# A change to a kernel

A Trainium2 kernel in raw Bass. Each change is traced through the code before it is run; then its result is given, and at the end why.

## The inputs

From the reference program:

~~~python
D_MODEL = 1024
BATCH = 1
SEQ = 128
DEPTH = 2
DEC_BATCH = 1
DEC_SEQ = 512
PAST_LEN = 128
GRID_W = 64
EPS = 1e-6
ML_HEADS = 4
ML_DIM = 64
ML_WIDTH = ML_HEADS * ML_DIM
ML_CHUNK = 128
CM_GROUPS = 4
CM_DIM = 64
CM_WIDTH = CM_GROUPS * CM_DIM
CM_CHUNK = 128
MLA_HEADS = 8
MLA_NOPE = 64
MLA_ROPE = 32
MLA_V = 64
MLA_Q_RANK = 256
MLA_KV_RANK = 256
MLA_WIDTH = MLA_HEADS * MLA_V
MLA_QBLOCK = 128
ROPE_AXIS = MLA_ROPE // 2
ROPE_THETA = 10000.0
MIX_WIDTH = ML_WIDTH + CM_WIDTH + MLA_WIDTH
IN_SPLITS = (ML_WIDTH, ML_WIDTH, ML_WIDTH, ML_WIDTH, ML_HEADS, ML_HEADS, ML_HEADS, ML_HEADS, CM_WIDTH, CM_WIDTH, MLA_Q_RANK, MLA_KV_RANK, MLA_ROPE)
IN_COLS = 4 * ML_WIDTH + 4 * ML_HEADS + 2 * CM_WIDTH + MLA_Q_RANK + MLA_KV_RANK + MLA_ROPE
PEER_HEADS = 8
PEER_NKEYS = 128
PEER_EXPERTS = PEER_NKEYS * PEER_NKEYS
PEER_DKEY = 256
PEER_TOPK = 16
PEER_TOKBLOCK = 128
kernel_name = 'hybrid_mlstm_sgu_mla_peer_diffusion_step'
~~~

The reference program's inputs, by name, type and shape:

~~~text
x_prompt: float32 [1, 128, 1024]
x_sample: float32 [1, 512, 1024]
c: float32 [1, 1024]
cache_mla_ckv: float32 [1, 2, 128, 256]
cache_mla_krope: float32 [1, 2, 128, 32]
state_mlstm_C: float32 [1, 2, 2, 4, 64, 64]
state_mlstm_n: float32 [1, 2, 2, 4, 64]
state_mlstm_m: float32 [1, 2, 2, 4]
c_ctx: float32 [1024]
norm1_g: float32 [2, 1024]
ada_w: float32 [2, 1024, 6144]
ada_b: float32 [2, 6144]
w_in: float32 [2, 1024, 2096]
mlstm_gate_b: float32 [2, 16]
cm_norm_g: float32 [2, 256]
cm_ws: float32 [2, 4, 128, 128]
cm_b: float32 [2, 4, 128]
mla_q_norm_g: float32 [2, 256]
mla_w_uq: float32 [2, 256, 768]
mla_kv_norm_g: float32 [2, 256]
mla_w_ukv: float32 [2, 256, 1024]
w_out: float32 [2, 1024, 1024]
norm2_g: float32 [2, 1024]
peer_w_q: float32 [2, 1024, 2048]
peer_subkeys: float32 [2, 2, 128, 128]
peer_u: float32 [2, 16384, 1024]
peer_v: float32 [2, 16384, 1024]
final_g: float32 [1024]
~~~

## The kernel

This version passes the check below. Parts that the changes do not touch are left out, as marked.

~~~python
import math
from contextlib import ExitStack
import numpy as np
import concourse.bass as bass
from concourse import mybir
F32 = mybir.dt.float32
F32R = mybir.dt.float32r
BF16 = mybir.dt.bfloat16
U32 = mybir.dt.uint32
ALU = mybir.AluOpType
ACT = mybir.ActivationFunctionType
AX = mybir.AxisListType
P = 128
# ... lines 14 to 19 stand in the diff
EPS = 1e-6
H = 4
HD = 64
AH = 8
ROPE = 32
QK = HD + ROPE
KT = NT + 1
# ... lines 27 to 33 left out
MASKED = -1e30
ROWS = 36
# ... lines 36 to 41 left out
PASSES = ((0, 0), (0, 1), (1, 0))
# ... lines 43 to 51 left out
    def sem(self, name):
        s = self.nc.alloc_semaphore(name)
        self.sems.append(s)
        return s
def chain_of(eng, sem):
    count = [0]
    def link(ins):
        count[0] += 1
        ins.then_inc(sem, 1)
        eng.wait_ge(sem, count[0])
    return link
def build_program(nc, a, o, upto=99):
    K = Kernel(nc, a, o)
    ctx = ExitStack()
    dbg = o.get("dbg")
    def sb(name, shape, dt=F32, stack=ctx):
        return stack.enter_context(nc.sbuf_tensor(name, shape, dt))
# ... lines 69 to 71 left out
    ident = sb("ident", [P, P])
# ... lines 73 to 78 left out
    ps = ctx.enter_context(nc.psum_tensor("ps", [P, 8, 512], F32))
    g_dram = nc.dram_tensor("g_dram", [2, 2, D], F32, kind="Internal").ap()
    gates_dram = nc.dram_tensor("gates_dram", [NB, P, NKEYS * GB], F32, kind="Internal").ap()
    def normalise(act, dve, pe, which, n, first=lambda: None):
        sh, sc = 2 * which, 2 * which + 1
        xn, places = n["x_n"], n["places"]
        def span(t):
            return slice(t * P, (t + 1) * P)
        if act is not None:
            def high(t):
                act.wait_ge(n["ta"], t + 1)
                act.wait_ge(n["td"], t + 1)
                act.activation(n["hi"][:, :, span(t)], n["whole"](t), ACT.Copy).then_inc(n["hs"], 1)
            act.activation(rstd[:, 0:NT], ss[:, 0:NT], ACT.Sqrt, bias=eps_col[:, 0:1], scale=1.0 / D).then_inc(n["rt"], 1)
# ... lines 93 to 107 left out
        if dve is not None:
# ... lines 109 to 111 left out
            def scaled(t):
                if t >= 2:
                    dve.wait_ge(n["tp"], t - 1)
                dve.tensor_scalar(xn[:, t % 2, :], x[:, t, :], rstd[:, t:t + 1], None,
                                  ALU.mult).then_inc(n["xn"], 1)
            def low(t):
                dve.wait_ge(n["hs"], t + 1)
                dve.tensor_tensor(n["lo"][:, :, span(t)], n["whole"](t), n["hi"][:, :, span(t)],
                                  ALU.subtract).then_inc(n["ls"], 1)
# ... lines 121 to 136 left out
        if pe is not None:
            for t in range(NT):
                pe.wait_ge(n["xn"], t + 1)
# ... lines 140 to 146 left out
    def squares(act, sem, done, t, junk):
        act.activation(junk, x[:, t, :], ACT.Square, accum_out=ss[:, t:t + 1]).then_inc(sem, 1)
        act.wait_ge(sem, done + 1)
# ... lines 150 to 171 left out
        for half in range(2):
# ... lines 173 to 194 left out
    def modulation_copies(act, m, rows, after=None):
        def copy(j):
# ... lines 197 to 201 left out
            act.activation(rows[:, j % 2, :], ps[0:2, j % 2, :], ACT.Copy).then_inc(m["copied"], 1)
# ... lines 203 to 225 left out
    with nc.Block() as block:
        @block.sync
        def _(sp):
            sp.dma_start(x[:, :, :], a["x"].rearrange("(t p) d -> p t d", p=P)).then_inc(load, 16)
            sp.dma_start(ident[:, :], a["ident"]).then_inc(load, 16)
            sp.dma_start(cT[:, :, :], a["cT"]).then_inc(load, 16)
            sp.wait_ge(load, 48)
        @block.vector
        def _(dve):
            dve.memset(eps_col[:, :], EPS).then_inc(pre, 1)
            dve.memset(one_col[:, :], 1.0).then_inc(pre, 1)
            dve.wait_ge(pre, 2)
        @block.scalar
        def _(act):
            act.wait_ge(load, 48)
            act.activation(cT[:, :, :], cT[:, :, :], ACT.Silu).then_inc(silu, 1)
            act.wait_ge(silu, 1)
# ... lines 243 to 252 left out
    s0 = ExitStack()
    n1_hi = sb("n1_hi", [P, KD, T], F32R, stack=s0)
# ... lines 255 to 268 stand in the diff
    mqT = sb("mqT", [P, 2, T], stack=s2)
    s3 = ExitStack()
    w_raw = sb("w_raw", [P, 2, KD, 256], stack=s3)
    w_hi = sb("w_hi", [P, 2, KD, 256], F32R, stack=s3)
    w_lo = sb("w_lo", [P, 2, KD, 256], F32R, stack=s3)
# ... lines 274 to 278 left out
    s4 = ExitStack()
# ... lines 280 to 285 left out
    r_u = sb("r_u", [ROWS, T], stack=s4)
    r_prev = sb("r_prev", [ROWS, NT], stack=s4)
    r_end = sb("r_end", [ROWS, NT], stack=s4)
    r_dec = sb("r_dec", [ROWS, NT], stack=s4)
    r_m = sb("r_m", [ROWS, 1], stack=s4)
# ... lines 291 to 297 stand in the diff
    wT = sb("wT", [P, 2, 512], stack=s4)
    swT = sb("swT", [P, 2, 512], stack=s4)
    kw = sb("kw", [P, 2, 256], stack=s4)
    nd = sb("nd", [P, H, HD + 1], stack=s4)
    dd = sb("dd", [P, 2, H], stack=s4)
    wsT = sb("wsT", [P, H, P], stack=s4)
    cmb = sb("cmb", [P, H], stack=s4)
    normg = sb("normg", [P, 3, 256], stack=s4)
    s4.close()
# ... lines 307 to 324 stand in the diff
    ring = [wring[:, i, :, :] for i in range(3)]
    with nc.Block() as block:
        @block.sync
        def _(sp):
            modulation_loads(sp, mod_sems, ring, xn[0:2, :, 0:512], a["ada_w"][DEPTH - 1], a["ada_bT"][DEPTH - 1],
                             lambda j: None)
        @block.tensor
        def _(pe):
            modulation_products(pe, mod_sems, ring, xn[0:2, :, 0:512])
        @block.scalar
        def _(act):
            for t in range(NT):
                squares(act, first_squares, t, t, gate2[:, 0, :])
            modulation_copies(act, mod_sems, xn[0:2, :, 0:512])
# ... lines 339 to 348 left out
    n1 = dict(tp=K.sem("n1_psum"), ta=K.sem("n1_act"), td=K.sem("n1_dve"), rt=K.sem("n1_root"),
              xn=K.sem("n1_xn"), mod=mod_final, x_n=xn, hs=K.sem("n1_hi_ready"), ls=K.sem("n1_lo_ready"), hi=n1_hi, lo=n1_lo,
# ... lines 351 to 354 left out
    def project(l):
        def done(c):
            return NT * (c + 1) if c < CMQ else NT * CMQ + 4 * (c - CMQ + 1)
        with nc.Block() as block:
            @block.sync
            def _(sp):
                sp.dma_start(normT[:, :, :], a["normT"][l]).then_inc(a_load, 16)
                for c in range(9):
                    if c >= 2:
                        sp.wait_ge(w_split, c - 1)
                    sp.dma_start(w_raw[:, c % 2, :, :], a["w_in"][l, c]).then_inc(w_slot[c % 2], 16)
                    if c == 3:
                        sp.wait_ge(n1["ls"], NT)
                        sp.dma_start(gate1[:, :, :], g_dram[0].partition_broadcast(P)).then_inc(g_load, 16)
                        sp.dma_start(gate2[:, :, :], g_dram[1].partition_broadcast(P)).then_inc(g_load, 16)
                        for g, to in enumerate((cqT, ckvT)):
                            sp.dma_start(to[:, :, 0:512], a["ada_g"][l, g].partition_broadcast(P)).then_inc(g_load, 16)
            @block.tensor
            def _(pe):
# ... lines 374 to 401 left out
            def _(act):
                def high_w(c):
# ... lines 404 to 407 left out
                    act.activation(w_hi[:, c % 2, :, :], w_raw[:, c % 2, :, :], ACT.Copy).then_inc(w_high, 1)
# ... lines 409 to 413 left out
                act.wait_ge(n1["xn"], NT)
                n = squared = 0
                for c in range(9):
                    for i in range(NT if c < CMQ else 4):
                        act.wait_ge(proj_psum, n + 1)
                        if c < CMQ:
                            act.activation(proj[:, i, c, :], ps[:, n % 4, 0:256], ACT.Copy).then_inc(proj_taken, 1)
                        else:
                            b, half = i // 2, i % 2
                            to, rows = (mqT, P) if c == CMQ else (smallT, QK)
                            act.activation(to[0:rows, b, half * HALF:(half + 1) * HALF], ps[0:rows, n % 4, 0:HALF],
                                           ACT.Copy).then_inc(proj_taken, 1)
                        n += 1
                        if c in (CV, CQ, CKV):
                            act.wait_ge(proj_taken, n)
                            at = 3 * i + (CV, CQ, CKV).index(c)
                            act.activation(xn[:, 0, 0:256], proj[:, i, c, :], ACT.Square, accum_out=ss[:, at:at + 1]).then_inc(sq15, 1)
# ... lines 431 to 438 left out
            def _(pool):
                for c in range(9):
                    pool.wait_ge(w_high, c + 1)
                    pool.tensor_tensor(w_lo[:, c % 2, :, :], w_raw[:, c % 2, :, :], w_hi[:, c % 2, :, :],
                                       ALU.subtract).then_inc(w_split, 1)
            @block.vector
            def _(dve):
                link = chain_of(dve, a_chain)
                dve.wait_ge(a_load, 16)
                for w in range(2):
                    for v in range(2):
                        dve.scalar_tensor_tensor(modT[:, 2 * w + 1, :, v], modT[:, 2 * w + 1, :, v], 1.0,
                                                 normT[:, w, :], ALU.add, ALU.mult).then_inc(mod_final, 1)
                dve.wait_ge(mod_final, 4)
                normalise(None, dve, None, 0, dict(n1, link=link))
                dve.wait_ge(g_load, 64)
                for gate, bias in ((gate1, cqT), (gate2, ckvT)):
                    both = gate[:, :, :].rearrange("p v (a b) -> p v a b", a=2)
# ... lines 457 to 462 stand in the diff
    kq_psum = K.sem("kq_psum")
    kq_taken = K.sem("kq_taken")
# ... lines 465 to 485 left out
    def mixers(l):
        with nc.Block() as block:
            @block.sync
            def _(sp):
# ... lines 490 to 502 stand in the diff
                sp.wait_ge(c_ready, 2 * 1)
# ... lines 504 to 509 stand in the diff
                    b = 2 * (t % 2)
                    if t >= 2:
                        pe.wait_ge(kq_taken, t - 1)
                    pe.transpose(ps[:, b, 0:P], proj[:, t, MK, 0:P], ident[:, :])
                    pe.transpose(ps[:, b, P:2 * P], proj[:, t, MK, P:2 * P], ident[:, :]).then_inc(kq_psum, 1)
                for t in range(NT):
                    pe.wait_ge(normed, t + 1)
                    if t >= 2:
                        pe.wait_ge(lat_taken, t - 1)
# ... lines 519 to 525 stand in the diff
                    for g in range(H):
                        ins = pe.matmul(ps[:, 6 + t % 2, g * HD:(g + 1) * HD], wsT[:, g, :],
                                        proj[:, t, CV, g * HD:(g + 1) * HD], start=True, stop=True)
# ... lines 529 to 545 left out
                def weights_and_scores(n):
                    t, d = tile(n), n % 2
                    span = slice(t * P, (t + 1) * P)
                    if n >= 2:
                        pe.wait_ge(w_exp, n - 1)
# ... lines 551 to 557 stand in the diff
                        pe.wait_ge(sw_ready, n)
                    for m in range(H):
                        hp, hh = m // 2, m % 2
                        part = slice(hp * HD, (hp + 1) * HD)
                        ins = pe.matmul(ps[:, 2 + hp, hh * P:(hh + 1) * P], mkT[part, hh, span], mqT[part, hh, span],
# ... lines 563 to 565 left out
                for n in range(2 * NT):
                    s, d, t = n // 2, n % 2, tile(n)
                    span = slice(t * P, (t + 1) * P)
# ... lines 569 to 598 left out
            def _(act):
# ... lines 600 to 602 left out
                for t in range(NT):
                    act.wait_ge(kq_psum, t + 1)
                    act.activation(mkT[:, :, t * P:(t + 1) * P], ps[:, 2 * (t % 2), 0:2 * P].rearrange("p (a b) -> p a b", a=2),
                                   ACT.Copy).then_inc(kq_taken, 1)
                act.wait_ge(nf_ready, 1)
# ... lines 608 to 614 stand in the diff
                    act.activation(cqT[:, :, t * P:(t + 1) * P], ps[:, 4 + t % 2, 0:2 * P].rearrange("p (a b) -> p a b", a=2), ACT.Copy)
                    act.activation(ckvT[:, :, kt * P:(kt + 1) * P],
                                   ps[:, 4 + t % 2, 2 * P:4 * P].rearrange("p (a b) -> p a b", a=2),
                                   ACT.Copy).then_inc(lat_taken, 1)
# ... lines 619 to 634 left out
            def _(dve):
# ... lines 636 to 645 left out
                link(dve.tensor_scalar(r_f[:, :], smallT[0:ROWS, 1, :], gate_b[:, 1:2], None, ALU.add))
                dve.scalar_tensor_tensor(r_e[:, :], r_f[:, :], -1.0, r_f[:, :], ALU.mult, ALU.min).then_inc(nf_ready, 1)
                turning = xn[HD:QK, 1, 0:NS * P]
                dve.tensor_copy(krT[HD:QK, 0:P], smallT[HD:QK, 0, 0:P])
# ... lines 650 to 656 stand in the diff
                    for i, c in enumerate((CV, CQ, CKV)):
                        ins = dve.scalar_tensor_tensor(proj[:, t, c, :], proj[:, t, c, :], rstd[:, 3 * t + i:3 * t + i + 1],
                                                       normg[:, i, :], ALU.mult, ALU.mult)
# ... lines 660 to 691 left out
                for t in range(NT):
                    dve.wait_ge(sgu_psum, t + 1)
                    for g in range(H):
                        span = slice(g * HD, (g + 1) * HD)
# ... lines 696 to 710 left out
                def weighted(n):
# ... lines 712 to 716 left out
                    dve.scalar_tensor_tensor(pair(swT[:, d, :]), ps[:, 2:4, 0:2 * P], HD ** -0.5, pair(wT[:, d, :]),
                                             ALU.mult, ALU.mult).then_inc(sw_ready, 1)
                    if s < NT - 1:
                        if n >= 2:
                            dve.wait_ge(c_psum, n - 1)
                        dve.scalar_tensor_tensor(heads(kw[:, d, :]), heads(proj[:, t, MK, :]), HD ** -0.5,
                                                 col(cols[:, R_WK * NT + t, 32 * d:32 * d + H], HD), ALU.mult,
                                                 ALU.mult).then_inc(kw_ready, 1)
                weighted(0)
                for n in range(2 * NT):
# ... lines 727 to 742 left out
                    if s < NT - 1:
                        dve.wait_ge(c_psum, n + 1)
                        to = 5 if s == 0 else s + 1
                        for m in range(H):
# ... lines 747 to 749 left out
                            ins = dve.scalar_tensor_tensor(cn[part, d, to, hh, :], cn[part, d, s, hh, :],
                                                           dec[part, d * H + h, t:t + 1],
                                                           ps[part, 7, hh * (HD + 1):(hh + 1) * (HD + 1)], ALU.mult, ALU.add)
                        ins.then_inc(c_ready, 1)
                link(dve.tensor_tensor(mixed[:, :, 0:256], mixed[:, :, 0:256], bwd[:, :, :], ALU.add))
                dve.wait_ge(sig_done, 1)
# ... lines 756 to 764 stand in the diff
    k_psum = K.sem("k_psum")
    k_act = K.sem("k_act")
# ... lines 767 to 772 left out
    pt_psum = K.sem("pt_psum")
    pt_taken = K.sem("pt_taken")
# ... lines 775 to 804 stand in the diff
                        pe.wait_ge(q_act, h - 1)
                        pe.wait_ge(q_dve, h - 1)
                    for k in range(2):
                        pe.matmul(ps[0:QK, b, :], wuq[:, k, h * QK:(h + 1) * QK], cqT[:, k, P:T], start=(k == 0), stop=(k == 1))
                    for k in range(2):
                        pe.matmul(ps[0:QK, b + 1, 0:P], wuq[:, k, h * QK:(h + 1) * QK], cqT[:, k, 0:P], start=(k == 0), stop=(k == 1))
                    for k in range(2):
                        ins = pe.matmul(ps[HD:QK, b + 2, :], wqs[:, k, h * ROPE:(h + 1) * ROPE], cqT[:, k, P:T],
                                        start=(k == 0), stop=(k == 1))
# ... lines 814 to 820 stand in the diff
                        pe.wait_ge(k_act, h - 1)
                    for k in range(2):
                        pe.matmul(ps[0:HD, b, :], wuk[:, k, h * HD:(h + 1) * HD], ckvT[:, k, 0:512], start=(k == 0), stop=(k == 1))
# ... lines 824 to 833 left out
                pe.wait_ge(k_act, AH)
                pe.wait_ge(v_dve, KT)
                pe.wait_ge(kr_ready, 1)
                def scores(n):
                    h, t = units[n]
                    lo, hi, _ = keys(t)
# ... lines 840 to 856 left out
                def attend(n):
                    h, t = units[n]
                    pe.wait_ge(pt_taken, n + 1)
                    if n >= 2:
                        pe.wait_ge(o_taken, n - 1)
# ... lines 862 to 872 left out
                        attend(n - 1)
                attend(len(units) - 1)
# ... lines 875 to 894 stand in the diff
                for h in range(AH):
                    b = 3 * (h % 2)
                    act.wait_ge(q_psum, h + 1)
                    act.activation(qT[0:HD, h, P:T], ps[0:HD, b, :], ACT.Copy)
                    act.activation(qT[:, h, 0:P], ps[0:QK, b + 1, 0:P], ACT.Copy).then_inc(q_act, 1)
                for h in range(AH):
# ... lines 901 to 903 left out
                    act.activation(kT[0:HD, h, 512:768], ps[0:HD, b + 1, 0:256], ACT.Copy).then_inc(k_act, 1)
                for n, (h, t) in enumerate(units):
                    lo, hi, _ = keys(t)
                    act.wait_ge(max_ready, n + 1)
                    if n >= 2:
                        act.wait_ge(pt_psum, n - 1)
# ... lines 910 to 924 stand in the diff
                for h in range(AH):
                    b = 3 * (h % 2)
                    dve.wait_ge(q_psum, h + 1)
                    link(dve.tensor_tensor(rot[HD:QK, 0, :], ps[HD:QK, b, :], cos_sin[HD:QK, 0, :], ALU.mult))
                    link(dve.tensor_tensor(rot[HD:QK, 1, :], ps[HD:QK, b + 2, :], cos_sin[HD:QK, 1, :], ALU.mult))
                    dve.tensor_tensor(qT[HD:QK, h, P:T], rot[HD:QK, 0, :], rot[HD:QK, 1, :], ALU.add).then_inc(q_dve, 1)
                    dve.wait_ge(q_dve, h + 1)
                dve.tensor_copy(kT[HD:QK, :, :], krT[HD:QK, :].unsqueeze(1).to_broadcast([ROPE, AH, KT * P])).then_inc(kr_ready, 1)
# ... lines 933 to 935 left out
                def maxima(n):
                    h, t = units[n]
                    lo, hi, _ = keys(t)
                    dve.wait_ge(s_psum, n + 1)
                    if n >= 4:
                        dve.wait_ge(o_taken, n - 3)
                    link(dve.tensor_reduce(amax[:, n % 4, 0:1],
                                           ps[:, 2 * (n % 2):2 * (n % 2) + 2, :].rearrange("p a b -> p (a b)")[:, 0:hi - lo], AX.X, ALU.max))
                    dve.tensor_scalar(amax[:, n % 4, 1:2], amax[:, n % 4, 0:1], -SCALE, None, ALU.mult).then_inc(max_ready, 1)
# ... lines 945 to 951 left out
                def finish(n):
# ... lines 953 to 956 left out
                    dve.tensor_scalar(mixed[:, t, 512 + h * HD:512 + (h + 1) * HD], ps[:, 6 + n % 2, 0:HD],
                                      amax[:, n % 4, 3:4], None, ALU.mult).then_inc(o_taken, 1)
                    dve.wait_ge(o_taken, n + 1)
                maxima(0)
                for n in range(len(units)):
                    if n + 1 < len(units):
                        maxima(n + 1)
                    turned(n)
# ... lines 965 to 979 stand in the diff
    s65 = ExitStack()
    slots = sb("slots", [P, 3, T], stack=s65)
    s7 = ExitStack()
    h2T = sb("h2T", [P, KD, T], stack=s7)
    xn2 = sb("xn2", [P, 2, D], stack=s7)
    wq = sb("wq", [P, 2, KD, 512], stack=s7)
# ... lines 986 to 1028 left out
    n2 = dict(tp=K.sem("n2_psum"), ta=K.sem("n2_act"), td=K.sem("n2_dve"), rt=K.sem("n2_root"),
              xn=K.sem("n2_xn"), x_n=xn2, hs=K.sem("hi_ready"), ls=K.sem("lo_ready"), hi=h_hi, lo=h_lo,
# ... lines 1031 to 1050 left out
    def retrieve(l):
        ring2 = [wq[:, 0, :, :], wq[:, 1, :, :], h2T[:, :, 0:512]]
        rows2 = xn2[0:2, :, 0:512]
        with nc.Block() as block:
            @block.sync
            def _(sp):
                sp.dma_start(skT[:, :, :], a["skT"][l]).then_inc(d_load, 16)
                sp.dma_start(iota16[:, :], a["iota16"]).then_inc(d_load, 16)
                for c in range(4):
                    if c >= 2:
                        sp.wait_ge(wq_split, 4 * (c - 1))
                    sp.dma_start(wq[:, c % 2, :, :], a["wq"][l, c]).then_inc(wq_slot[c % 2], 16)
                def slot_free(j):
                    if j < 2:
                        sp.wait_ge(wq_split, 12 + 4 * j)
                    else:
                        sp.wait_ge(hi_ready, NT)
                        sp.wait_ge(lo_ready, NT)
                modulation_loads(sp, mod_sems, ring2, rows2, a["ada_w"][l], a["ada_bT"][l], slot_free)
            @block.tensor
            def _(pe):
# ... lines 1072 to 1101 left out
                for t in range(NT):
# ... lines 1103 to 1109 left out
                    pe.transpose(ps[:, b, 2 * P:3 * P], best[:, t, :, :].rearrange("p h s -> p (h s)"), ident[:, :]).then_inc(slot_psum, 1)
            @block.scalar
            def _(act):
                def first():
                    for j in range(2):
                        act.wait_ge(wq_slot[0], 16)
                        act.activation(wq_hi[:, j, :, :], wq[:, 0, :, j * P:(j + 1) * P], ACT.Copy).then_inc(wq_high, 1)
                normalise(act, None, None, 1, n2)
                first()
                def high_wq(j):
# ... lines 1120 to 1123 left out
                    act.activation(wq_hi[:, j % 2, :, :], wq[:, j // 4 % 2, :, (j % 4) * P:(j % 4 + 1) * P],
                                   ACT.Copy).then_inc(wq_high, 1)
                for n in range(4 * RH):
# ... lines 1127 to 1132 left out
                    act.activation(pqT[:, j % 2, half * HALF:(half + 1) * HALF], ps[:, half, 0:HALF], ACT.Copy).then_inc(pq_taken, 1)
# ... lines 1134 to 1139 left out
                for t in range(NT):
                    act.wait_ge(slot_psum, t + 1)
                    act.activation(slots[:, :, t * P:(t + 1) * P], ps[:, 6 + t % 2, 0:3 * P].rearrange("p (a b) -> p a b", a=3),
                                   ACT.Copy).then_inc(slot_taken, 1)
            @block.vector
            def _(dve):
# ... lines 1146 to 1215 left out
                for u in range(2 * NT):
# ... lines 1217 to 1228 left out
                    dve.tensor_reduce(keysel[:, u // 2, u % 2, :], hot[:, u % 3, :, :], AX.X, ALU.add).then_inc(picked, 1)
            @block.gpsimd
            def _(pool):
                def low_wq(j):
                    pool.wait_ge(wq_high, j + 1)
                    pool.tensor_tensor(wq_lo[:, j % 2, :, :], wq[:, j // 4 % 2, :, (j % 4) * P:(j % 4 + 1) * P],
                                       wq_hi[:, j % 2, :, :], ALU.subtract).then_inc(wq_split, 1)
                for j in range(3):
                    low_wq(j)
                for h in range(RH):
                    for j in range(2 * h + 3, min(2 * h + 5, 2 * RH)):
                        low_wq(j)
                    pool.wait_ge(sc_taken, 2 * h + 2)
                    if h >= 2:
                        pool.wait_ge(cand_used, h - 1)
                    for i, ni, nj, at in STAIRS:
                        ins = pool.tensor_tensor(cand[:, h % 2, :, at:at + ni * nj].rearrange("p t (i j) -> p t i j", j=nj),
                                                 col(topv[:, :, h, 0, i:i + ni], nj),
                                                 topv[:, :, h, 1, 0:nj].unsqueeze(2).to_broadcast([P, NT, ni, nj]), ALU.add)
                    ins.then_inc(cand_ready, 1)
                for u in range(2 * NT):
                    t, half = u // 2, u % 2
                    pool.wait_ge(hot_ready, u + 1)
                    at = hot[:, u % 3, :, :].rearrange("p (h s) j -> p h s j", h=RH)
                    pool.tensor_tensor(at, at, topf[:, t, :, half, :].unsqueeze(2).to_broadcast([P, RH, TOP, TOP]),
                                       ALU.mult).then_inc(hot_times, 1)
# ... lines 1255 to 1265 left out
    def gate_matrices(l):
        quads = GB // 4
        turns = NB // 2
        with nc.Block() as block:
            @block.sync
            def _(sp):
                sp.dma_start(iota[:, :], a["iota"]).then_inc(e_load, 16)
                for j in range(2):
                    sp.dma_start(u_raw[:, j, :, :], a["u"][l, j]).then_inc(u_in[j], 16)
                with sp.Fori(0, turns) as i:
                    for b in range(2):
                        sp.wait_ge(gm_taken, i * (2 * quads) + (b + 1) * quads + 8)
                        sp.dma_start(gates_dram[i * 2 + b], gmat[:, 1 - b, :, :].rearrange("p a b -> p (a b)")).then_inc(gm_stored[b], 16)
                sp.wait_ge(gm_stored[0], 16 * turns + 16)
            @block.vector
            def _(dve):
                dve.wait_ge(e_load, 16)
                dve.sem_inc(staged, 1)
                with dve.Fori(0, turns) as i:
                    dve.tensor_copy(stage[:, :, :], slots[:, :, bass.ds(i * (2 * GB), 2 * GB)]).then_inc(staged, 1)
                    dve.wait_ge(staged, i + 2)
                    for q in range(2 * quads):
                        s = q % HOTS
                        dve.wait_ge(hots_used, i * (2 * quads) + q + 1)
                        for r in range(4):
                            n = q * 4 + r
                            if r == 0:
                                dve.tensor_scalar(hot2[:, s, r, :], iota[:, :], stage[:, 1, n:n + 1], None, ALU.is_equal)
                            ins = dve.tensor_scalar(hot1[:, s, r, :], iota[:, :], stage[:, 0, n:n + 1], stage[:, 2, n:n + 1],
                                                    ALU.is_equal, ALU.mult)
                        ins.then_inc(hots_ready, 1)
                    dve.wait_ge(hots_ready, i * (2 * quads) + 2 * quads)
                    dve.wait_ge(hots_pool, i * (2 * quads) + 2 * quads)
                    dve.wait_ge(hots_act, i * (2 * quads) + 2 * quads)
            @block.gpsimd
            def _(pool):
                pool.wait_ge(e_load, 16)
                with pool.Fori(0, turns) as i:
                    pool.wait_ge(staged, i + 2)
                    for q in range(2 * quads):
                        pool.wait_ge(hots_used, i * (2 * quads) + q + 1)
                        pool.sem_inc(pool_quads, 1)
                        for r in range(1, 3):
                            n = q * 4 + r
                            ins = pool.tensor_scalar(hot2[:, q % HOTS, r, :], iota[:, :], stage[:, 1, n:n + 1], None, ALU.is_equal)
                        ins.then_inc(hots_pool, 1)
            @block.tensor
            def _(pe):
                pe.sem_inc(hots_used, HOTS)
                with pe.Fori(0, turns) as i:
                    for q in range(2 * quads):
                        s = q % HOTS
                        pe.wait_ge(hots_ready, i * (2 * quads) + q + 1)
                        pe.wait_ge(hots_pool, i * (2 * quads) + q + 1)
                        pe.wait_ge(hots_act, i * (2 * quads) + q + 1)
                        pe.wait_ge(gm_taken, i * (2 * quads) + q + 1)
                        for r in range(4):
                            ins = pe.matmul(ps[:, q % 8, r * P:(r + 1) * P], hot2[:, s, r, :], hot1[:, s, r, :], start=True, stop=True)
                        ins.then_inc(hots_used, 1)
            @block.scalar
            def _(act):
# ... lines 1327 to 1330 left out
                with act.Fori(0, turns) as i:
                    def gather(n):
# ... lines 1333 to 1336 left out
                        act.activation(gmat[:, 1 - b, :, q * 4:(q + 1) * 4], ps[:, n % 8, :].rearrange("p (t k) -> p k t", t=4),
                                       ACT.Copy).then_inc(gm_taken, 1)
# ... lines 1339 to 1366 left out
    def experts(l):
        with nc.Block() as block:
            @block.sync
            def _(sp):
# ... lines 1371 to 1395 left out
            def _(pe):
# ... lines 1397 to 1432 left out
            def _(act):
                def high_u(g, j):
                    act.wait_ge(u_in[j % 2], g * (NG // 2 * 16) + j // 2 * 16 + 16)
                    act.wait_ge(hid_psum, g * NG + j + 1)
                    act.activation(u_hi[:, j % 2, :, :], u_raw[:, j % 2, :, :], ACT.Copy).then_inc(u_high, 1)
                def high_v(g, j):
                    act.wait_ge(v_in[j % 2], g * (NG // 2 * 16) + j // 2 * 16 + 16)
                    act.wait_ge(out_psum, g * UNITS + 2 * UNITS)
                    act.activation(v_hi[:, j, :], v_raw[:, j % 2, :], ACT.Copy).then_inc(v_high, 1)
                def group(g, p, first=False, last=False):
                    for j in range(NG):
# ... lines 1444 to 1454 left out
                        act.activation(a_hi[:, p, j, :].rearrange("p (a b) -> p a b", a=2), ps[:, b:b + 2, 0:HALF],
                                       ACT.Copy).then_inc(a_high, 1)
# ... lines 1457 to 1469 left out
            def _(pool):
                pool.sem_inc(u_split, 2)
                with pool.Fori(0, GROUPS) as g:
                    for j in range(NG):
                        pool.wait_ge(u_high, g * NG + j + 1)
                        pool.tensor_tensor(u_lo[:, j % 2, :, :], u_raw[:, j % 2, :, :], u_hi[:, j % 2, :, :],
                                           ALU.subtract).then_inc(u_split, 1)
            @block.vector
            def _(dve):
# ... lines 1479 to 1483 left out
                def low_v(g, j):
                    dve.wait_ge(v_high, g * NG + j + 1)
                    dve.tensor_tensor(v_lo[:, j, :], v_raw[:, j % 2, :], v_hi[:, j, :], ALU.subtract).then_inc(v_split, 1)
                def gate(g, p, first=False):
                    for j in range(NG):
# ... lines 1489 to 1498 left out
                        dve.tensor_tensor(a_lo[:, p, j, :].rearrange("p (a b) -> p a b", a=2), ps[:, b:b + 2, 0:HALF],
                                          a_hi[:, p, j, :].rearrange("p (a b) -> p a b", a=2), ALU.subtract).then_inc(a_ready, 1)
                def add(g, p, after=None):
                    for c in range(UNITS):
                        t, half = c // 2, c % 2
                        dve.wait_ge(out_psum, g * UNITS + c + 1 + 2 * UNITS)
                        span = slice(half * 512, (half + 1) * 512)
                        dve.tensor_tensor(y[:, t, span], ps[:, 4 + (2 * p + c) % 4, :], y[:, t, span], ALU.add).then_inc(y_added, 1)
# ... lines 1507 to 1519 left out
                def residual(t):
                    dve.wait_ge(y_added, (GROUPS - 1) * UNITS + 2 * t + 2 + 4)
# ... lines 1522 to 1528 stand in the diff
    f_load = K.nc.alloc_semaphore("f_load")
    f_sq = K.nc.alloc_semaphore("f_sq")
    f_norm = K.nc.alloc_semaphore("f_norm")
    f_out = K.nc.alloc_semaphore("f_out")
    with nc.Block() as block:
        @block.sync
        def _(sp):
            sp.dma_start(fg[:, :], a["final_g"].partition_broadcast(P)).then_inc(f_load, 16)
            for t in range(NT):
                sp.wait_ge(f_norm, t + 2)
                sp.dma_start(o["y"][t * P:(t + 1) * P, :], x[:, t, :]).then_inc(f_out, 16)
            sp.wait_ge(f_out, 16 * NT)
        @block.scalar
        def _(act):
            act.activation(rstd[:, 0:NT], ss[:, 0:NT], ACT.Sqrt, bias=eps_col[:, 0:1], scale=1.0 / D).then_inc(f_sq, 1)
        @block.vector
        def _(dve):
            dve.wait_ge(f_sq, 1)
            dve.wait_ge(f_load, 16)
            dve.reciprocal(rstd[:, 0:NT], rstd[:, 0:NT]).then_inc(f_norm, 1)
            dve.wait_ge(f_norm, 1)
            for t in range(NT):
                dve.scalar_tensor_tensor(x[:, t, :], x[:, t, :], rstd[:, t:t + 1], fg[:, :], ALU.mult,
                                         ALU.mult).then_inc(f_norm, 1)
ROPE_SWAP = np.r_[8:16, 0:8, 24:32, 16:24]
def constants():
    f = np.float32
    eye = np.eye(P, dtype=f)
    s, t = np.arange(P)[:, None], np.arange(P)[None, :]
    maskb = np.stack([np.where(s <= t, 0.0, MASKED), np.where(s >= t, 0.0, MASKED)], axis=1).astype(f)
    sel8 = np.zeros((ROWS, 8, P), f)
# ... lines 1560 to 1564 left out
    position = np.arange(NS * P)
    row, column = (position // grid_w).astype(f), (position % grid_w).astype(f)
    ang = np.concatenate([row[None] * freqs[:, None]] * 2 + [column[None] * freqs[:, None]] * 2).astype(f)
    sign = np.where(np.arange(ROPE) % axis < axis // 2, -1.0, 1.0).astype(f)[:, None]
# ... lines 1569 to 1575 stand in the diff
def blocks(w, width):
    n, d, c = w.shape
    return np.ascontiguousarray(w.reshape(n, d // P, P, c // width, width).transpose(0, 3, 2, 1, 4))
def lay_out(x_prompt, x_sample, c, cache_mla_ckv, cache_mla_krope, state_mlstm_C, state_mlstm_n, state_mlstm_m,
# ... lines 1580 to 1603 left out
    return {
# ... lines 1605 to 1612 left out
        "wsT": cm_ws.transpose(0, 3, 1, 2), "cmb": cm_b.transpose(0, 2, 1),
        "normg": np.stack([cm_norm_g, mla_q_norm_g, mla_kv_norm_g], axis=1),
        "cacheT": cache_mla_ckv[0].transpose(0, 2, 1).reshape(L, 2, P, P).transpose(0, 2, 1, 3),
# ... lines 1616 to 1622 stand in the diff
        "final_g": final_g,
        **constants(),
    }
OUTPUTS = {"y": (T, D), "ckv": (DEPTH, P, 256), "kr": (DEPTH, ROPE, P), "cn": (DEPTH, P, 2, 2, HD + 1),
# ... lines 1627 to 1642 left out
~~~

## The check

Each version is built for the chip and then run in the instruction-level simulator with its race detector on. The run must end, and the outputs must be finite and agree with the reference within bounds. A version can fail by a data race, a semaphore race, a deadlock, NaN or inf, wrong values, a read of memory that it has not written, or a refusal by the build. The simulator fills memory that was never written with NaN and refuses most reads of bytes that still belong to an earlier tile.

## Change 1, to the kernel above

~~~diff
--- before.py
+++ after.py
@@ -14,6 +14,7 @@
 D = 1024
 KD = D // P
 DEPTH = 2
+DEPTH_RUN = DEPTH
 NT = 5
 T = NT * P
 NS = 4
@@ -255,14 +256,17 @@
     n1_lo = sb("n1_lo", [P, KD, T], F32R, stack=s0)
     s0.close()
     s1 = ExitStack()
-    hT = sb("hT", [P, KD, T], stack=s1)
+    wuq = sb("wuq", [P, 2, AH * QK], stack=s1)
+    wqs = sb("wqs", [P, 2, AH * ROPE], stack=s1)
+    wuk = sb("wuk", [P, 2, 512], stack=s1)
+    wuv = sb("wuv", [P, 2, 512], stack=s1)
     mixed = sb("mixed", [P, NT, D], stack=s1)
+    cos_sin = sb("cos_sin", [QK, 2, NS * P], stack=s1)
     xn = sb("xn", [P, 2, D], stack=s1)
     gate1 = sb("gate1", [P, 2, D], stack=s1)
     cqT = sb("cqT", [P, 2, T], stack=s1)
     ckvT = sb("ckvT", [P, 2, KT * P], stack=s1)
     krT = sb("krT", [QK, KT * P], stack=s1)
-    cos_sin = sb("cos_sin", [QK, 2, NS * P], stack=s1)
     s2 = ExitStack()
     proj = sb("proj", [P, NT, 7, 256], stack=s2)
     smallT = sb("smallT", [QK, 2, T], stack=s2)
@@ -291,7 +295,8 @@
     gate_b = sb("gate_b", [ROWS, 2], stack=s4)
     m0 = sb("m0", [ROWS, 1], stack=s4)
     sel8 = sb("sel8", [ROWS, 8, P], stack=s4)
-    maskb = sb("maskb", [P, 2, P], stack=s4)
+    maskb = sb("maskb", [P, 2, P], BF16, stack=s4)
+    ident_b = sb("ident_b", [P, P], BF16, stack=s4)
     cols = sb("cols", [P, 4 * NT, ROWS], stack=s4)
     dec = sb("dec", [P, 8, NT], stack=s4)
     cn = sb("cn", [P, 2, 6, 2, HD + 1], stack=s4)
@@ -307,18 +312,20 @@
     s2.close()
     s5 = ExitStack()
     qT = sb("qT", [QK, AH, T], stack=s5)
-    kT = sb("kT", [P, AH, KT * P], stack=s5)
+    kT = sb("kT", [QK, AH, KT * P], stack=s5)
     val = sb("val", [P, KT, 512], stack=s5)
     prob = sb("prob", [P, 2, T], stack=s5)
     probT = sb("probT", [P, 2, T], stack=s5)
-    wuq = sb("wuq", [P, 2, AH * QK], stack=s5)
-    wqs = sb("wqs", [P, 2, AH * ROPE], stack=s5)
-    wuk = sb("wuk", [P, 2, 512], stack=s5)
-    wuv = sb("wuv", [P, 2, 512], stack=s5)
     rot = sb("rot", [QK, 2, 512], stack=s5)
     amax = sb("amax", [P, 4, 4], stack=s5)
-    wout = sb("wout", [P, KD, 512], stack=s5)
+    wout = sb("wout", [P, 2, KD, 256], stack=s5)
     s5.close()
+    s55 = ExitStack()
+    mix_hi = sb("mix_hi", [P, KD, T], F32R, stack=s55)
+    mix_lo = sb("mix_lo", [P, KD, T], F32R, stack=s55)
+    wout_hi = sb("wout_hi", [P, 2, KD, 256], F32R, stack=s55)
+    wout_lo = sb("wout_lo", [P, 2, KD, 256], F32R, stack=s55)
+    s55.close()
     s1.close()
     mod_sems = modulation_sems("mod", K.sem)
     first_squares = K.nc.alloc_semaphore("first_squares")
@@ -457,6 +464,7 @@
                     dve.tensor_tensor(both, both, bias[:, :, 0:512].unsqueeze(1).to_broadcast([P, 2, 2, 512]), ALU.add)
     b_load = K.sem("b_load")
     rows_load = K.sem("rows_load")
+    c_load = K.sem("c_load")
     b_out = K.sem("b_out")
     b_chain = K.sem("b_chain")
     normed = K.sem("normed")
@@ -490,13 +498,15 @@
                 sp.dma_start(cos_sin[HD:QK, :, :], a["cos_sin"]).then_inc(rows_load, 16)
                 sp.dma_start(gate_b[:, :], a["gate_b"][l]).then_inc(rows_load, 16)
                 loads = [(m0[:, :], a["m0"][l]), (sel8[:, :, :], a["sel8"]),
-                         (maskb[:, :, :], a["maskb"]), (wsT[:, :, :], a["wsT"][l]), (cmb[:, :], a["cmb"][l]),
+                         (maskb[:, :, :], a["maskb"]), (ident_b[:, :], a["ident_b"]), (wsT[:, :, :], a["wsT"][l]), (cmb[:, :], a["cmb"][l]),
                          (normg[:, :, :], a["normg"][l].partition_broadcast(P)), (cn[:, :, 1, :, :], a["cn0"][l]),
                          (ckvT[:, :, P:2 * P], a["cacheT"][l]), (krT[HD:QK, P:2 * P], a["kr_cacheT"][l])]
                 for dst, src in loads:
                     sp.dma_start(dst, src).then_inc(b_load, 16)
+                for dst, name in ((wuq, "wuq"), (wqs, "wqs"), (wuk, "wuk"), (wuv, "wuv")):
+                    sp.dma_start(dst[:, :, :], a[name][l]).then_inc(c_load, 16)
                 sp.wait_ge(rows_load, 32)
-                sp.wait_ge(b_load, 16 * 9)
+                sp.wait_ge(b_load, 16 * 10)
                 sp.wait_ge(normed, NT)
                 sp.dma_start(o["ckv"][l], proj[:, 0, CKV, :]).then_inc(b_out, 16)
                 sp.dma_start(o["kr"][l], smallT[HD:QK, 0, 0:P]).then_inc(b_out, 16)
@@ -504,6 +514,7 @@
                 sp.dma_start(o["cn"][l], cn[:, :, 5, :, :]).then_inc(b_out, 16)
                 sp.dma_start(o["m"][l], r_m[:, :]).then_inc(b_out, 16)
                 sp.wait_ge(b_out, 64)
+                sp.wait_ge(c_load, 64)
             @block.tensor
             def _(pe):
                 for t in range(NT):
@@ -519,7 +530,7 @@
                     for i, (c, h) in enumerate(((CQ, 0), (CQ, 1), (CKV, 0), (CKV, 1))):
                         ins = pe.transpose(ps[:, 4 + t % 2, i * P:(i + 1) * P], proj[:, t, c, h * P:(h + 1) * P], ident[:, :])
                     ins.then_inc(lat_psum, 1)
-                pe.wait_ge(b_load, 16 * 9)
+                pe.wait_ge(b_load, 16 * 10)
                 for t in range(NT):
                     if t >= 2:
                         pe.wait_ge(sgu_taken, t - 1)
@@ -551,7 +562,7 @@
                     for m in range(H):
                         h = (m % 2) * 2 + m // 2
                         at_m = ps[:, d, m * P:(m + 1) * P]
-                        pe.matmul(at_m, ident[:, :], maskb[:, d, :], start=True, stop=False)
+                        pe.matmul(at_m, ident_b[:, :], maskb[:, d, :], start=True, stop=False)
                         ins = pe.matmul(at_m, sel8[:, d * H + h, :], r_u[:, span], start=False, stop=True)
                     ins.then_inc(w_psum, 1)
                     if n >= 1:
@@ -608,7 +619,7 @@
                 act.activation(r_e[:, :], r_e[:, :], ACT.Exp).then_inc(log_ready, 1)
                 act.wait_ge(log_ready, 1)
                 act.activation(r_e[:, :], r_e[:, :], ACT.Ln, bias=1.0).then_inc(log_ready, 1)
-                act.wait_ge(b_load, 16 * 9)
+                act.wait_ge(b_load, 16 * 10)
                 for t in range(NT):
                     act.wait_ge(lat_psum, t + 1)
                     kt = 0 if t == 0 else t + 1
@@ -650,7 +661,7 @@
                 dve.tensor_tensor(krT[HD:QK, 2 * P:], smallT[HD:QK, 0, P:], cos_sin[HD:QK, 0, :], ALU.mult)
                 link(dve.tensor_tensor(turning, smallT[HD:QK, 1, P:], cos_sin[HD:QK, 1, :], ALU.mult))
                 link(dve.tensor_tensor(krT[HD:QK, 2 * P:], krT[HD:QK, 2 * P:], turning, ALU.add))
-                dve.wait_ge(b_load, 16 * 9)
+                dve.wait_ge(b_load, 16 * 10)
                 dve.wait_ge(root15, 1)
                 link(dve.reciprocal(rstd[:, 0:15], rstd[:, 0:15]))
                 for t in range(NT):
@@ -756,9 +767,9 @@
                 link(dve.tensor_tensor(mixed[:, :, 0:256], mixed[:, :, 0:256], proj[:, :, MO, :], ALU.mult))
         if upto >= 3:
             attention(l)
-    c_load = K.sem("c_load")
-    wq_load = K.sem("wq_load")
-    wout_half = [K.sem(f"wout_half{i}") for i in range(2)]
+    wout_slot = [K.sem(f"wout_slot{i}") for i in range(2)]
+    wout_high = K.sem("wout_high")
+    wout_split = K.sem("wout_split")
     q_psum = K.sem("q_psum")
     q_act = K.sem("q_act")
     q_dve = K.sem("q_dve")
@@ -775,30 +786,29 @@
     o_psum = K.sem("o_psum")
     o_taken = K.sem("o_taken")
     mt_psum = K.sem("mt_psum")
-    mt_taken = K.sem("mt_taken")
+    mt_high = K.sem("mt_high")
+    mt_low = K.sem("mt_low")
     y_psum = K.sem("y_psum")
     y_taken = K.sem("y_taken")
-    x_half = K.sem("x_half")
-    x_mixed = K.sem("x_mixed")
+    x_mixed = [K.sem(f"x_mixed{c}") for c in range(4)]
     c_squares = K.sem("c_squares")
     c_chain = K.sem("c_chain")
     def attention(l):
         units = [(h, t) for h in range(AH) for t in range(NT)]
+        def turned_mix(t):
+            b = 2 * (t % 2)
+            return ps[:, b:b + 2, :].rearrange("p a (c d) -> p (a c) d", d=P)
         def keys(t):
             return (0, P, [0]) if t == 0 else (P, KT * P, list(range(1, KT)))
         with nc.Block() as block:
             @block.sync
             def _(sp):
-                sp.dma_start(wuq[:, :, :], a["wuq"][l]).then_inc(wq_load, 16)
-                sp.dma_start(wqs[:, :, :], a["wqs"][l]).then_inc(wq_load, 16)
-                sp.dma_start(wuk[:, :, :], a["wuk"][l]).then_inc(c_load, 16)
-                sp.dma_start(wuv[:, :, :], a["wuv"][l]).then_inc(c_load, 16)
-                sp.dma_start(wout[:, :, :], a["w_out"][l, 0]).then_inc(wout_half[0], 16)
-                sp.wait_ge(o_taken, AH * NT)
-                sp.dma_start(kT[:, :, 0:512], a["w_out"][l, 1]).then_inc(wout_half[1], 16)
+                for c in range(4):
+                    if c >= 2:
+                        sp.wait_ge(wout_split, c - 1)
+                    sp.dma_start(wout[:, c % 2, :, :], a["w_out"][l, c]).then_inc(wout_slot[c % 2], 16)
             @block.tensor
             def _(pe):
-                pe.wait_ge(wq_load, 32)
                 for h in range(AH):
                     b = 3 * (h % 2)
                     if h >= 2:
@@ -814,7 +824,6 @@
                     ins.then_inc(q_psum, 1)
                 pe.wait_ge(q_act, AH)
                 pe.wait_ge(q_dve, AH)
-                pe.wait_ge(c_load, 32)
                 for h in range(AH):
                     b = 2 * (h % 2)
                     if h >= 2:
@@ -875,20 +884,23 @@
                 pe.wait_ge(o_taken, len(units))
                 for t in range(NT):
                     if t >= 2:
-                        pe.wait_ge(mt_taken, t - 1)
+                        pe.wait_ge(mt_low, t - 1)
                     for k in range(KD):
                         ins = pe.transpose(ps[:, 2 * (t % 2) + k // 4, (k % 4) * P:(k % 4 + 1) * P], mixed[:, t, k * P:(k + 1) * P], ident[:, :])
                     ins.then_inc(mt_psum, 1)
-                pe.wait_ge(mt_taken, NT)
-                for half in range(2):
-                    pe.wait_ge(wout_half[half], 16)
+                for c in range(4):
+                    pe.wait_ge(wout_split, c + 1)
                     for t in range(NT):
-                        n = half * NT + t
-                        if n >= 2:
-                            pe.wait_ge(y_taken, n - 1)
+                        n = c * NT + t
+                        if c == 0:
+                            pe.wait_ge(mt_low, t + 1)
+                        if n >= 4:
+                            pe.wait_ge(y_taken, n - 3)
                         for k in range(KD):
-                            ins = pe.matmul(ps[:, 4 + n % 2, :], hT[:, k, t * P:(t + 1) * P], (wout[:, k, :], kT[:, k, 0:512])[half],
-                                            start=(k == 0), stop=(k == KD - 1))
+                            for i, (ml, wl) in enumerate(PASSES):
+                                ins = pe.matmul(ps[:, 4 + n % 4, 0:256], (mix_hi, mix_lo)[ml][:, k, t * P:(t + 1) * P],
+                                                (wout_hi, wout_lo)[wl][:, c % 2, k, :],
+                                                start=(k == 0 and i == 0), stop=(k == KD - 1 and i == 2))
                         ins.then_inc(y_psum, 1)
             @block.scalar
             def _(act):
@@ -910,15 +922,29 @@
                     act.activation(prob[:, n % 2, 0:hi - lo],
                                    ps[:, 2 * (n % 2):2 * (n % 2) + 2, :].rearrange("p a b -> p (a b)")[:, 0:hi - lo], ACT.Exp,
                                    bias=amax[:, n % 4, 1:2], scale=SCALE, accum_out=amax[:, n % 4, 2:3]).then_inc(p_ready, 1)
+                def high_wout(c):
+                    act.wait_ge(wout_slot[c % 2], 16 * (c // 2 + 1))
+                    if c >= 2:
+                        act.wait_ge(y_psum, NT * (c - 1))
+                    act.activation(wout_hi[:, c % 2, :, :], wout[:, c % 2, :, :], ACT.Copy).then_inc(wout_high, 1)
+                act.wait_ge(o_taken, len(units))
+                high_wout(0)
                 for t in range(NT):
                     act.wait_ge(mt_psum, t + 1)
-                    b = 2 * (t % 2)
-                    act.activation(hT[:, :, t * P:(t + 1) * P], ps[:, b:b + 2, :].rearrange("p a (c d) -> p (a c) d", d=P),
-                                   ACT.Copy).then_inc(mt_taken, 1)
-                act.wait_ge(x_half, NT)
+                    act.activation(mix_hi[:, :, t * P:(t + 1) * P], turned_mix(t), ACT.Copy).then_inc(mt_high, 1)
+                high_wout(1)
+                high_wout(2)
+                high_wout(3)
                 for t in range(NT):
-                    act.wait_ge(x_mixed, t + 1)
-                    squares(act, c_squares, t, t, prob[:, :, :].rearrange("p a b -> p (a b)")[:, 0:D])
+                    for c in range(4):
+                        act.wait_ge(x_mixed[c], t + 1)
+                    squares(act, c_squares, t, t, mixed[:, 0, :])
+            @block.gpsimd
+            def _(pool):
+                for c in range(4):
+                    pool.wait_ge(wout_high, c + 1)
+                    pool.tensor_tensor(wout_lo[:, c % 2, :, :], wout[:, c % 2, :, :], wout_hi[:, c % 2, :, :],
+                                       ALU.subtract).then_inc(wout_split, 1)
             @block.vector
             def _(dve):
                 link = chain_of(dve, c_chain)
@@ -965,15 +991,18 @@
                     if n >= 1:
                         finish(n - 1)
                 finish(len(units) - 1)
-                for half in range(2):
+                for t in range(NT):
+                    dve.wait_ge(mt_high, t + 1)
+                    dve.tensor_tensor(mix_lo[:, :, t * P:(t + 1) * P], turned_mix(t), mix_hi[:, :, t * P:(t + 1) * P],
+                                      ALU.subtract).then_inc(mt_low, 1)
+                for c in range(4):
                     for t in range(NT):
-                        n, v = half * NT + t, (0 if t == 0 else 1)
-                        span = slice(half * 512, (half + 1) * 512)
+                        n, v = c * NT + t, (0 if t == 0 else 1)
+                        span = slice(c * 256, (c + 1) * 256)
                         dve.wait_ge(y_psum, n + 1)
-                        link(dve.tensor_tensor(xn[:, n % 2, 0:512], ps[:, 4 + n % 2, :], gate1[:, v, span], ALU.mult))
+                        link(dve.tensor_tensor(xn[:, n % 2, 0:256], ps[:, 4 + n % 4, 0:256], gate1[:, v, span], ALU.mult))
                         dve.sem_inc(y_taken, 1)
-                        ins = dve.tensor_tensor(x[:, t, span], x[:, t, span], xn[:, n % 2, 0:512], ALU.add)
-                        ins.then_inc((x_half, x_mixed)[half], 1)
+                        dve.tensor_tensor(x[:, t, span], x[:, t, span], xn[:, n % 2, 0:256], ALU.add).then_inc(x_mixed[c], 1)
     s6 = ExitStack()
     h_hi = sb("h_hi", [P, KD, T], F32R, stack=s6)
     h_lo = sb("h_lo", [P, KD, T], F32R, stack=s6)
@@ -1522,7 +1551,7 @@
                     link(dve.tensor_tensor(y[:, t, :], y[:, t, :], gate2[:, (0 if t == 0 else 1), :], ALU.mult))
                     dve.tensor_tensor(x[:, t, :], x[:, t, :], y[:, t, :], ALU.add).then_inc(x_done, 1)
                 add(GROUPS - 1, 1, residual)
-    with nc.Fori(0, DEPTH) as l:
+    with nc.Fori(0, DEPTH_RUN) as l:
         layer(l)
         clear_counts()
     fg = sb("fg", [P, D])
@@ -1569,7 +1598,7 @@
     cos_sin = np.stack([np.cos(ang), np.sin(ang) * sign], axis=1).astype(f)
     bf16 = mybir.dt.np(BF16)
     return {
-        "ident": eye, "maskb": maskb, "sel8": sel8, "cos_sin": cos_sin,
+        "ident": eye, "ident_b": eye.astype(bf16), "maskb": maskb.astype(bf16), "sel8": sel8, "cos_sin": cos_sin,
         "iota": np.tile(np.arange(NKEYS, dtype=f), (P, 1)),
         "iota16": np.tile(np.arange(TOP, dtype=f), (P, 1)).astype(bf16),
     }
@@ -1616,7 +1645,7 @@
         "kr_cacheT": cache_mla_krope[0].transpose(0, 2, 1),
         "wuq": halves(mla_w_uq), "wqs": halves(uq[..., HD:][..., ROPE_SWAP]),
         "wuk": halves(ukv[..., :HD]), "wuv": halves(ukv[..., HD:]),
-        "w_out": blocks(w_out, 512), "wq": blocks(peer_w_q, 512),
+        "w_out": blocks(w_out, 256), "wq": blocks(peer_w_q, 512),
         "skT": peer_subkeys.transpose(0, 3, 1, 2),
         "u": peer_u.reshape(L, NKEYS, NKEYS, KD, P).transpose(0, 1, 4, 3, 2),
         "v": peer_v.reshape(L, NKEYS, NKEYS, D),
~~~

### Trace

**Step 1. The hunks in order.**
- `DEPTH_RUN = DEPTH`: a new name, used by the layer loop `Fori(0, DEPTH_RUN)`.
- s1: `hT` goes; `wuq`, `wqs`, `wuk`, `wuv` enter before `mixed`; `cos_sin` moves to after `mixed`.
- s4: `maskb` becomes BF16; `ident_b` is new.
- s5: `kT` has QK partitions; the four weights leave; `wout` becomes `[P, 2, KD, 256]`.
- s55 is new: `mix_hi`, `mix_lo`, `wout_hi`, `wout_lo`, laid where s5 lay.
- mixers: `c_load` is created earlier; an `ident_b` load is added; four weight loads raise `c_load`; `b_load` counts go 9 to 10 on four waiters; the mask matmul uses `ident_b`.
- attention semaphores: `wout_slot[2]`, `wout_high`, `wout_split`, `mt_high`, `mt_low`, `x_mixed[4]` replace the old ones.
- attention sync: four chunks of `w_out`. PE: three passes per k, 256 columns, banks 4 to 7. ACT: `high_wout`, `mix_hi`. Pool: `wout_lo`. DVE: `mix_lo`, and the residual by chunk.
- Host: `ident_b`, bf16 `maskb`, and `w_out` in 256-wide blocks.

**Step 2. Does the s1 layout collide with s0?** s0 holds `n1_hi` and `n1_lo`, each 8·640·4 = 20480 bytes, so 0 to 40960. s1 is now 6144 + 2048 + 4096 + 4096 = 16384, `mixed` to 36864, `cos_sin` (2·512·4 = 4096) to 40960. So `xn` starts at 40960, as it did after `hT` and `mixed`. The weights and `cos_sin` are loaded in mixers, in a later Block than project, whose matmuls read n1. `sp.wait_ge(c_load, 64)` ends that stream, covering four loads of 16, before the attention Block. The removed `wq_load` and `c_load` waits on PE are covered.

**Step 3. The mask matmul and the count of 10.** Loads listed: m0, sel8, maskb, ident_b, wsT, cmb, normg, cn, ckvT, krT, which is ten, so 160. All printed waiters use `16 * 10`. Both operands of the mask product are bf16; the mask of -1e30 lies in bf16's range, and the identity product keeps it large. `start=True` opens the group in bank d, then the fp32 product with `sel8` accumulates in fp32 PSUM. Before the first bf16 read, PE waits on `b_load` of 160, ahead of the scores. Nothing wrong there.

**Step 4. s5 against s55, in bytes from the end of s1.**
s5, one tensor after another:
- `qT` 8·640·4 = 20480: 0 to 20480
- `kT` 8·768·4 = 24576: to 45056
- `val` 6·512·4 = 12288: to 57344
- `prob` 2·640·4 = 5120: to 62464
- `probT` 5120: to 67584
- `rot` 2·512·4 = 4096: to 71680
- `amax` 4·4·4 = 64: to 71744
- `wout` 2·8·256·4 = 16384: 71744 to 88128

s55, from the same base, since `s5.close()` precedes it:
- `mix_hi` 20480: 0 to 20480
- `mix_lo`: to 40960
- `wout_hi` 16384: to 57344
- `wout_lo` 16384: 57344 to 73728

`wout_lo` ends 1984 bytes past the start of `wout`. Its slot 1 is 65536 to 73728, so the last 1984 bytes of `wout_lo[:, 1]` are the first 1984 bytes of `wout[:, 0]` (all of k=0 and nearly all of k=1). The sizes are all multiples of 32, so rounding to 32 bytes changes nothing; `wuq` and its kin, 16384 bytes, formerly stood before `wout`.

**Step 5. Is that overlap ordered?** Trace the chunks.
- sp loads c=0 into `wout[:, 0]`, c=1 into `wout[:, 1]`; at c=2 it does `sp.wait_ge(wout_split, 1)` and writes `wout[:, 0]` again.
- ACT: after `o_taken`, `high_wout(0)` copies slot 0, `wout_high` = 1. Pool subtracts into `wout_lo[:, 0]` (57344 to 65536), `wout_split` = 1. This frees the c=2 DMA.
- ACT makes five `mix_hi` copies, then `high_wout(1)`, `wout_high` = 2.
- Pool, c=1: `pool.wait_ge(wout_high, 2)`, then writes `wout_lo[:, 1]`, bytes 65536 to 73728.

The c=2 DMA writes 71744 to 79936. Does the Pool write at c=1 follow it? `wout_high` = 2 comes from ACT, which had waited `wout_slot[1]` for 16 and, earlier, `wout_slot[0]` for 16, never for 32. So nothing makes the Pool write wait for the second slot-0 load. Does the DMA follow the Pool write? It waits only for `wout_split` 1, and the c=1 subtraction raises it to 2. So neither waits for the other: two writers of bytes 71744 to 73728 with no order.

**Step 6. What follows on those bytes.** `high_wout(2)` waits `wout_slot[0]` at 32 and `y_psum` at 5. `y_psum` of 5 needs only `wout_split` 1 on PE, so ACT's read of `wout[:, 0]` can also meet Pool's c=1 write unordered. Unless the load lands only after PE's c=1 reads, either `wout_lo` of chunk 1 or chunk 2 itself is spoiled, so on a chip values could also be wrong. PE's c=1 products read `wout_lo[:, 1]` after `wout_split` 2, with the c=2 load possibly still writing. The semaphores protect slots by name, and the shared bytes escape them.

**Step 7. Other s55 reuse.** `mix_hi` lies on `qT`, `mix_lo` on `kT`, `wout_hi` on the end of `kT` and `val`, `wout_lo` slot 0 on `prob` and part of `probT`. ACT waits `o_taken` of all units before `high_wout(0)`; Pool comes after `wout_high`; DVE is itself the last to raise `o_taken`. The last attend of PE and its reads precede that count. `rot` and `amax` under slot 1 are last read before it too. This part closes.

**Step 8. PSUM and waits in the projection.** Transposes for t use banks 2·(t%2) and the next. ACT reads them at `mt_psum`, DVE at `mt_high`, so the two do not meet in a bank; PE at t=2 waits `mt_low` 1. Products use bank 4 + n%4: n=4 waits `y_taken` 1, and n=19 waits 16. ACT's `high_wout(2)` waits `y_psum` 5 and `high_wout(3)` waits 10, freeing slots of `wout_hi`; Pool's writes to the matching `wout_lo` come after. PE at c=2 needs `wout_split` 3, which follows. No cycle appears.

**Step 9. The tail.** The junk for `squares` is `mixed[:, 0, :]`, whose transposes finished before. ACT waits all four `x_mixed` at t+1, and each chunk's counter rises in t order. `w_out` in 256 blocks gives `[l, c]` of shape `[P, KD, 256]`, matching `wout[:, c % 2]`. `DEPTH_RUN` equals `DEPTH`, so both layers run; it is a knob, not a stub.

**Step 10. Weighing.** The overlap of `wout_lo[:, 1]` and `wout[:, 0]` is arithmetic on printed shapes, and the lack of an edge between the c=2 DMA and Pool's c=1 subtraction holds on every schedule. Any harm from the spoiled bytes would come after the detector's report. The remaining doubt is whether the allocator stacks s55 at the s5 base without extra padding. The forecast is a data race in the first layer's output projection.

Verdict before the run: it fails with a data race (chance of passing: 10 in 100).

### Result

The version failed with a data race.

~~~text
RaceCondition: Single-core race (core 0)
WRITE(wout_lo) without proper synchronization with prior op WRITE(wout) that updates wout_slot0 to 32, but this WRITE only waited on wout_slot0 >= 16. The prior op is SDMA packets on HWDGE queue of SP (qSPDynamicHW) engines 0,1,2,3,4,5,6,7,8,9,10,11,12,13,14,15 (#56 on engine 0).
Prior Instruction I-2878 :  SP DMACopy out=[dt.float32@wout_set:[[4096, 128], [1, 2048]], R64[SP_bcreg0_lo:SP_bcreg0_hi]] in=[dt.float32@in_w_out_set:R[SP_tmp_2876][[2048, 128], [1, 2048]], R64[SP_bcreg0_lo:SP_bcreg0_hi]] queue=qSPDynamicHW mode=Copy oob_is_err=True cce_op=AluOpType.bypass single_packet=False ant_dge_precooked=True  update:S[wout_slot0]+=16
Current Instruction I-4382 :  PL TensorTensor wait:S[wout_high]>=2 out=[dt.float32r@wout_lo_set+2048:[[4096, 128], [1, 2048]]] in=[dt.float32@wout_set+2048:[[4096, 128], [1, 2048]], dt.float32r@wout_hi_set+2048:[[4096, 128], [1, 2048]]] op=AluOpType.subtract  update:S[wout_split]++1
~~~

## Trying a fix

Steps 4 and 5 found this fault: the prior write is the c=2 load into `wout[:, 0]`, raising `wout_slot0` to 32; the current one is Pool's c=1 write of `wout_lo`, behind `wout_high` 2. Allocating `wout` behind `wout_lo` in s55 separates them and keeps the prefetch.

~~~diff
--- before.py
+++ after.py
@@ -319,5 +319,4 @@
     rot = sb("rot", [QK, 2, 512], stack=s5)
     amax = sb("amax", [P, 4, 4], stack=s5)
-    wout = sb("wout", [P, 2, KD, 256], stack=s5)
     s5.close()
     s55 = ExitStack()
@@ -326,4 +325,5 @@
     wout_hi = sb("wout_hi", [P, 2, KD, 256], F32R, stack=s55)
     wout_lo = sb("wout_lo", [P, 2, KD, 256], F32R, stack=s55)
+    wout = sb("wout", [P, 2, KD, 256], stack=s55)
     s55.close()
     s1.close()
~~~

`wout` now spans 73728 to 90112, past both `wout_lo` and the end of s5 at 71744, so its early loads touch no live attention tensor. The peak of s5 and s55 above s1 grows by 1984 bytes, yet the kernel before the change reached further. All semaphore counts stay as they were, and steps 7 and 8 hold. The remaining risk is a second fault in the projection tail or a left-out line that the first report hid. Chance of passing: 87 in 100.

The patched version passed the check.

The pass confirms that, with `wout` at 73728, behind `wout_lo`, the reported pair no longer shares bytes, and that the layout fits; the patched version was not run on a chip. The patch cures the fault by layout alone: it adds no wait and keeps both early loads and the whole change. It gives up 1984 bytes per partition at the top of this region. No other printed place needs mending.

## Why change 1 failed

The rule, from the code and the message: two accesses to the same bytes from different queues, at least one of them a write, need waits that order them, and a semaphore that guards a slot by name does not guard a second tensor laid on it. Before the change there was no `s55`, and no other tensor used in the attention Block lay over `wout`.

A chip could give wrong values too: the Trainium skill's architecture page calls unsynchronised concurrent access a real hazard, and here either write can destroy live weights (not run).

The trace in hindsight. The forecast was right. Steps 4 and 5 decided it, and both hold: the byte sums and the missing wait agree with the message. Step 2 leans on project's left-out matmul lines, and step 7 partly on left-out attention lines. Step 10's doubt about the allocator's base is settled as far as the pair goes: the message names exactly `wout_lo` slot 1 and the second load of `wout` slot 0, and the patched version, which only moved `wout`, passed. The spoiling of step 6 was not seen, since the detector stopped the run first. No second fault showed.

To carry over. When tensors leave a closed stack whose bytes a later stack reuses, add up both layouts again. For each old tensor still read or written during the later stack's life, check that no new tensor reaches into it or that waits order the accesses to the shared bytes; per-slot semaphores alone need not do so.
